# A change to a kernel

A Trainium2 kernel in Tile for eight cores. Each change is traced through the code before it is run; then its result is given, and at the end why.

## The inputs

From the reference program:

~~~python
D_MODEL = 1024
BATCH = 1
SEQ = 1024
DEPTH = 2
D_PLE = 256
N_MIXERS = 2
GDN_HEADS = 8
GDN_DK = 128
GDN_DV = 128
GDN_CONV = 4
GDN_CHUNK = 64
GDN_QK = GDN_HEADS * GDN_DK
GDN_V = GDN_HEADS * GDN_DV
GDN_IN = 2 * GDN_QK + 2 * GDN_V + 2 * GDN_HEADS
FOX_HEADS = 16
FOX_DH = 64
FOX_BLOCK = 128
FOX_W = FOX_HEADS * FOX_DH
FOX_IN = 4 * FOX_W + FOX_HEADS
N_GDN = (DEPTH + 1) // 2
N_FOX = DEPTH // 2
DN_ALPHA = (2 * DEPTH) ** 0.25
DN_BETA = (8 * DEPTH) ** -0.25
LN_EPS = 1e-5
RMS_EPS = 1e-6
kernel_name = 'hybrid_gdn_fox_deepnorm_ple'
F32 = jnp.float32
_drawn_inputs = setup_float32
def setup_float32(seed: int = 0) -> dict:
    key = jax.random.key(0)
    ks = jax.random.split(key, 20)
    nrm = jax.random.normal
    x = nrm(ks[0], (BATCH, SEQ, D_MODEL), F32)
    p = nrm(ks[1], (DEPTH, BATCH, SEQ, D_PLE), F32)
    ln_g = 1.0 + 0.02 * nrm(ks[2], (DEPTH, D_MODEL), F32)
    ln_b = 0.02 * nrm(ks[3], (DEPTH, D_MODEL), F32)
    ple_w_gate = nrm(ks[4], (DEPTH, D_MODEL, D_MODEL), F32) * D_MODEL ** -0.5
    ple_w_proj = nrm(ks[5], (DEPTH, D_PLE, D_MODEL), F32) * D_PLE ** -0.5
    gdn_w_in = nrm(ks[6], (N_GDN, D_MODEL, GDN_IN), F32) * D_MODEL ** -0.5
    gdn_conv_w = nrm(ks[7], (N_GDN, GDN_CONV, 2 * GDN_QK + GDN_V), F32) * GDN_CONV ** -0.5
    gdn_a_log = jnp.log(jax.random.uniform(ks[8], (N_GDN, GDN_HEADS), F32, 1.0, 16.0))
    dt = jnp.exp(jax.random.uniform(ks[9], (N_GDN, GDN_HEADS), F32, np.log(1e-3), np.log(1e-1)))
    gdn_dt_bias = dt + jnp.log(-jnp.expm1(-dt))
    gdn_norm_g = 1.0 + 0.02 * nrm(ks[10], (N_GDN, GDN_DV), F32)
    gdn_w_out = nrm(ks[11], (N_GDN, GDN_V, D_MODEL), F32) * (GDN_V ** -0.5) * DN_BETA
    fox_w_in = nrm(ks[12], (N_FOX, D_MODEL, FOX_IN), F32) * D_MODEL ** -0.5
    fox_b_f = jax.random.uniform(ks[13], (N_FOX, FOX_HEADS), F32, 1.0, 5.0)
    fox_q_norm_g = 1.0 + 0.02 * nrm(ks[14], (N_FOX, FOX_DH), F32)
    fox_k_norm_g = 1.0 + 0.02 * nrm(ks[15], (N_FOX, FOX_DH), F32)
    fox_w_out = nrm(ks[16], (N_FOX, FOX_W, D_MODEL), F32) * (FOX_W ** -0.5) * DN_BETA
    return {'x': x, 'p': p, 'ln_g': ln_g, 'ln_b': ln_b, 'ple_w_gate': ple_w_gate,
            'ple_w_proj': ple_w_proj, 'gdn_w_in': gdn_w_in, 'gdn_conv_w': gdn_conv_w,
            'gdn_a_log': gdn_a_log, 'gdn_dt_bias': gdn_dt_bias, 'gdn_norm_g': gdn_norm_g,
            'gdn_w_out': gdn_w_out, 'fox_w_in': fox_w_in, 'fox_b_f': fox_b_f,
            'fox_q_norm_g': fox_q_norm_g, 'fox_k_norm_g': fox_k_norm_g, 'fox_w_out': fox_w_out}
def setup_float32(seed=0):
    import zlib
    import numpy as np
    out = dict(_drawn_inputs(seed))
    spreads = {}
    factors = {'gdn_norm_g': 8.0, 'fox_q_norm_g': 8.0, 'fox_k_norm_g': 8.0}
    for name, (base, spread) in spreads.items():
        noise = np.random.default_rng([zlib.crc32(name.encode()), seed]).standard_normal(out[name].shape)
        drawn = base * np.exp(spread * noise) if base else spread * noise
        out[name] = __import__('jax').numpy.asarray(drawn.astype(out[name].dtype))
    for name, factor in factors.items():
        out[name] = (out[name] * factor).astype(out[name].dtype)
    return out
def setup_inputs():
    return {k: jnp.asarray(v).astype(jnp.bfloat16) for k, v in setup_float32(0).items()}
~~~

## The kernel

This version passes the check below. Parts that the changes do not touch are left out, as marked.

~~~python
import numpy as np
import ml_dtypes
from concourse import mybir
import concourse.bass as bass
from concourse.replica_groups import get_cc_xor_peer_info
BF = mybir.dt.bfloat16
F32 = mybir.dt.float32
AF = mybir.ActivationFunctionType
OP = mybir.AluOpType
AX = mybir.AxisListType
ALPHA = 4.0 ** 0.25
BIG = 1e30
GROUPS = [list(range(8))]
STAGE = 99
def input_shard_spec():
    return {}
def _odd(m, s, par):
    return m.reshape(128, 128 // (2 * s), 2, s)[:, :, par, :].reshape(128, 64)
def _consts():
    p = np.arange(128)
    r, c = p[:, None], p[None, :]
    full = [np.eye(128),
# ... lines 23 to 39 left out
    cb = np.concatenate(full, 1).astype(ml_dtypes.bfloat16)
# ... lines 41 to 46 left out
def kernel(tc, ins, outs):
    nc = tc.nc
    V, A, P, T, SY = nc.vector, nc.scalar, nc.gpsimd, nc.tensor, nc.sync
# ... lines 50 to 58 left out
    NCB = cb_np.shape[1] // 128
    x = ins["x"][0]
    gw = ins["gdn_w_in"][0]
    def bcl(ap, n=128):
        return ap.unsqueeze(2).broadcast_to([ap.shape[0], ap.shape[1], n])
    def bcm(ap, n):
        return ap.unsqueeze(1).broadcast_to([128, n, 128])
    with tc.sbuf_pool(name="main", bufs=1) as mp:
        cb = mp.tile([128, NCB, 128], BF, name="cb")
        ch = mp.tile([128, 8, 64], BF, name="ch")
        cf = mp.tile([128, 2, 128], F32, name="cf")
        ident = cb[:, 0, :]
        triu, ones = cf[:, 0, :], cf[:, 1, :]
        xown = mp.tile([128, 1024], BF, name="xown")
        oT = mp.tile([128, 8, 128], BF, name="oT")
        oR = mp.tile([128, 8, 128], BF, name="oR")
        wout = mp.tile([128, 8, 1024], BF, name="wout")
        wgate = mp.tile([128, 8, 1024], BF, name="wgate")
        fwqk = mp.tile([128, 8, 2064], BF, name="fwqk")
        lng = mp.tile([128, 2, 1024], BF, name="lng")
        lnb = mp.tile([128, 2, 1024], BF, name="lnb")
        gbb = mp.tile([128, 32], BF, name="gbb")
        uwc = mp.tile([128, 8, 2], BF, name="uwc")
        uwr = mp.tile([2, 1024], BF, name="uwr")
        gbr = mp.tile([32, 128], BF, name="gbr")
        gbc = mp.tile([128, 32], F32, name="gbc")
        ppj = mp.tile([128, 2, 1024], BF, name="ppj")
        fwv = mp.tile([128, 8, 1024], BF, name="fwv")
        pown = mp.tile([128, 2, 256], BF, name="pown")
        pT = mp.tile([128, 4, 128], BF, name="pT")
        x2 = mp.tile([128, 1024], BF, name="x2")
        x2T = mp.tile([128, 8, 128], BF, name="x2T")
        mhalf = mp.tile([128, 16], F32, name="mhalf")
        P.memset(mhalf[:], -0.5)
        mtmp = mp.tile([128, 1], F32, name="mtmp")
        epst = mp.tile([128, 2], F32, name="epst")
        P.memset(epst[:, 0:1], 1e-6)
        P.memset(epst[:, 1:2], 1e-5)
        def rsqa(dst, src, e, scale=1.0):
            s_i = A.activation(dst, src, AF.Sqrt, scale=scale, bias=epst[:, e:e + 1])
            V.reciprocal(dst, dst)
            return s_i
        rsv = []
        def rsq(dst, src, eps, scale=1.0):
            n = src.shape[1]
            rsv.append(V.tensor_scalar(out=dst, in0=src, scalar1=scale, scalar2=eps, op0=OP.mult, op1=OP.add))
            return P.tensor_tensor(out=dst, in0=dst, in1=mhalf[:, 0:n], op=OP.pow)
        def ln_rows(l, pst, after):
            gv = gbb[:].rearrange("p (l a k) -> p l a k", l=2, a=2)
            up = pst([128, 8, 2], F32)
            for m in range(8):
                for k in range(8):
                    T.matmul(up[:, m, :], lhsT=wgate[:, k, m * 128:(m + 1) * 128], rhs=gv[:, l, :, k], start=k == 0, stop=k == 7)
            with tc.issue_after(after.ins):
                V.tensor_copy(uwc[:], up[:])
        def ln_rows2(pst):
            ut = pst([2, 8, 128], BF)
            for m in range(8):
                T.transpose(ut[:, m, :], uwc[:, m, :], ident)
            V.tensor_copy(uwr[:], ut[:].rearrange("p m c -> p (m c)"))
        with tc.sbuf_pool(name="gdn", bufs=1) as gp, tc.psum_pool(name="psA", bufs=2) as pa:
            def PA(tag, shape, dt=F32):
                return pa.tile(shape, dt, tag=tag, name="pa_" + tag, bufs=2)
            xn = wout
            xT = gp.tile([128, 8, 1024], BF, name="xT")
            wz = gp.tile([128, 8, 128], BF, name="wz")
            wba = gp.tile([128, 8, 16], BF, name="wba")
            wba2 = gp.tile([128, 8, 2], BF, name="wba2")
            wqkv = gp.tile([128, 3, 8, 128], BF, name="wqkv")
            cwr = gp.tile([12, 128], BF, name="cwr")
            sel = gp.tile([24, 8, 128], BF, name="sel")
            alog = gp.tile([128, 1], BF, name="alog")
            dtb = gp.tile([128, 1], BF, name="dtb")
            ngc = gp.tile([128, 1], BF, name="ngc")
            ngf = gp.tile([128, 1], F32, name="ngf")
            wz0 = gp.tile([128, 256], BF, name="wz0")
            wproj = gp.tile([128, 4, 1024], BF, name="wproj")
            V.memset(wz0[:], 0.0)
            gwv = gw.rearrange("(k p) c -> p k c", p=128)
            def ldw(g):
                SY.dma_start(out=wqkv[:, g], in_=gwv[:, :, bass.ds(pid * 128 + g * 1024, 128)])
            def ldx(b):
                SY.dma_start(out=xn[:, b, :], in_=x[b * 128:(b + 1) * 128, :])
# ... lines 142 to 174 left out
            dg = gp.tile([128, 12, 128], BF, name="dg")
            cwT = gp.tile([128, 12], F32, name="cwT")
            hT = gp.tile([128, 3, 1028], BF, name="hT")
            for g in range(3):
                V.memset(hT[:, g, 0:3], 0.0)
            qkv = [gp.tile([128, 8, 128], BF, name=n) for n in ("qs", "ks", "vs")]
            ba = gp.tile([128, 8, 2], F32, name="ba")
            A.activation(mtmp[:], mhalf[:, 0:1], AF.Exp)
            def warm0(n, tag):
                w_ = PA(tag, [128, 256])
                for _ in range(n):
                    T.matmul(w_[:], lhsT=wz0[:, 0:128], rhs=wz0[:], start=True, stop=True)
            Rt = gp.tile([128, 8, 128], BF, name="Rt")
            Tt = gp.tile([128, 8, 128], BF, name="Tt")
            Xs = [gp.tile([128, 8, 128], BF, name=f"Xs{i}") for i in range(5)]
            def xpose(b):
                tp = PA(("x", "r")[b % 2], [128, 8, 128], BF)
                for k in range(8):
                    t_i = T.transpose(tp[:, k, :], xn[:, b, k * 128:(k + 1) * 128], ident)
                if b % 2 == 0:
                    V.tensor_copy(xT[:, :, b * 128:(b + 1) * 128], tp[:])
                else:
                    A.copy(xT[:, :, b * 128:(b + 1) * 128], tp[:])
                return t_i
            def proj_in(g, b0, nb, tag="pj", after=None):
                n = nb * 128
                hp = PA(tag, [128, n])
# ... lines 202 to 211 left out
            DT = gp.tile([128, 8, 128], F32, name="DT")
# ... lines 213 to 258 left out
            yy = gp.tile([128, 8, 2], F32, name="yy")
            ay = gp.tile([128, 8, 2], F32, name="ay")
            nea = gp.tile([128, 1], F32, name="nea")
            go = gp.tile([128, 8], F32, name="go")
            lbt = gp.tile([128, 8], F32, name="lbt")
            bo = gp.tile([128, 8], F32, name="bo")
            Gc = gp.tile([128, 8], F32, name="Gc")
            nGc = gp.tile([128, 8], F32, name="nGc")
            Gb = gp.tile([128, 8], F32, name="Gb")
            eG = gp.tile([128, 8, 2], F32, name="eG")
            eGd = gp.tile([128, 8], F32, name="eGd")
            beG = gp.tile([128, 8], F32, name="beG")
            glast = gp.tile([128, 8], F32, name="glast")
            Gs = gp.tile([128, 3, 8], BF, name="Gs")
            Gr = gp.tile([128, 8], F32, name="Gr")
            G24 = gp.tile([24, 128], BF, name="G24")
            DN = gp.tile([128, 8, 128], F32, name="DN")
            dgl = gp.tile([128, 8, 128], BF, name="dgl")
# ... lines 277 to 325 left out
            ss = gp.tile([128, 2, 8], F32, name="ss")
            kT = gp.tile([128, 8, 128], BF, name="kT")
            qT = gp.tile([128, 8, 128], BF, name="qT")
            kda = gp.tile([128, 8, 2, 128], BF, name="kda")
            vkb = gp.tile([128, 8, 2, 128], BF, name="vkb")
            Lb = gp.tile([128, 8, 128], BF, name="Lb")
            X6 = gp.tile([128, 8, 64], BF, name="X6")
            uw = hT[:].rearrange("p g t -> p (g t)")[:, 0:2048].rearrange("p (c a n) -> p c a n", a=2, n=128)
            AQ = wqkv[:, 0:2].rearrange("p a k n -> p (a k n)").rearrange("p (c a n) -> p c a n", a=2, n=128)
            sq2 = gp.tile([128, 2, 128], BF, name="sq2")
            szg = gp.tile([128, 8, 128], BF, name="szg")
            V.tensor_copy(ngf[:], ngc[:])
            pk = []
            def sumsq(h):
                c0 = h * 4
                cs = slice(c0, c0 + 4)
                for b in range(4):
                    V.tensor_tensor_reduce(out=Lb[:, c0 + b, :], in0=qkv[1][:, c0 + b, :], in1=qkv[1][:, c0 + b, :], scale=1.0, scalar=0.0,
                                           op0=OP.mult, op1=OP.add, accum_out=ss[:, 1, c0 + b:c0 + b + 1])
                pk.append(rsq(ss[:, 1, cs], ss[:, 1, cs], 4e-6))
# ... lines 346 to 360 left out
            def prep_q(h):
# ... lines 362 to 376 left out
                with tc.issue_after(pk[1].ins):
                    P.tensor_tensor(out=vkb[:, cs, 1, :], in0=k_, in1=bcl(beG[:, cs]), op=OP.mult)
                    P.tensor_tensor(out=vkb[:, cs, 0, :], in0=v_, in1=bcl(bo[:, cs]), op=OP.mult)
                    P.tensor_tensor(out=kda[:, cs, 0, :], in0=k_, in1=bcl(eGd[:, cs]), op=OP.mult)
            def par(ap, s, q):
                return ap.rearrange("p (n two s) -> p n two s", two=2, s=s)[:, :, q, :]
            def par2(t, cs, s, q):
                return t[:, cs, :].rearrange("p c (n two s) -> p c n two s", two=2, s=s)[:, :, :, q, :]
            def c4(ap, s):
                return ap.rearrange("p c (n s) -> p c n s", s=s)
            def bch(lev, s):
                return ch[:, lev, :].rearrange("p (n s) -> p n s", s=s).unsqueeze(1).broadcast_to([128, 4, 64 // s, s])
            def invert(g, lev):
# ... lines 390 to 402 left out
                if lev < 6:
                    X = Xs[lev - 1]
# ... lines 405 to 423 left out
            def mats(g):
                c0 = g * 2
                cs = slice(c0, c0 + 2)
                zp = PA("x", [128, 2, 256])
                for b in range(2):
                    T.matmul(zp[:, b, :], lhsT=Rt[:, c0 + b, :], rhs=vkb[:, c0 + b].rearrange("p a b -> p (a b)"), start=True, stop=True)
                A.copy(uw[:, cs].rearrange("p c a b -> p c (a b)"), zp[:])
                ap_ = PA("r", [128, 2, 2, 128])
                for b in range(2):
                    T.matmul(ap_[:, b, :, :], lhsT=uw[:, c0 + b, 1, :], rhs=kda[:, c0 + b, :, :], start=True, stop=False)
                    T.matmul(ap_[:, b, 1, :], lhsT=qkv[0][:, c0 + b, :], rhs=dgl[:, c0 + b, :], start=False, stop=True)
                V.tensor_copy(AQ[:, cs].rearrange("p c a b -> p (c a b)"), ap_[:].rearrange("p c a b -> p (c a b)"))
            Sb = [gp.tile([128, 128], BF, name=f"Sb{i}") for i in range(8)]
            oss = gp.tile([128, 8], F32, name="oss")
            ob = gp.tile([128, 8, 128], BF, name="ob")
            osq = gp.tile([128, 2, 128], BF, name="osq")
            def chain(c):
                sp = PA("t", [128, 128])
                T.matmul(sp[:], lhsT=kda[:, c, 0, :], rhs=uw[:, c, 0, :], start=True, stop=c == 0)
                if c > 0:
                    T.matmul(sp[:], lhsT=AQ[:, c, 0, :], rhs=Sb[c][:], start=False, stop=True)
                if c == 0:
                    V.tensor_copy(Sb[1][:], sp[:])
                else:
                    V.scalar_tensor_tensor(out=Sb[c + 1][:], in0=Sb[c][:], scalar=eG[:, c, 0:1], in1=sp[:], op0=OP.mult, op1=OP.add)
            def outs1(cl, tag):
                n = len(cl)
                op_ = PA(tag, [128, n, 128])
                for b, c in enumerate(cl):
                    T.matmul(op_[:, b, :], lhsT=kda[:, c, 1, :], rhs=uw[:, c, 0, :], start=True, stop=c == 0)
                    if c > 0:
                        mm = T.matmul(op_[:, b, :], lhsT=AQ[:, c, 1, :], rhs=Sb[c][:], start=False, stop=True)
                cs = slice(cl[0], cl[0] + n)
                for b, c in enumerate(cl):
                    a_i = A.activation(osq[:, b, :], op_[:, b, :], AF.Square, accum_out=oss[:, c:c + 1])
                p_i = rsq(oss[:, cs], oss[:, cs], 1e-6, 1.0 / 128)
                return cl, op_, mm, a_i, p_i, rsv[-1]
            def outs2(st_, tag2, after):
                cl, op_ = st_[:2]
                n = len(cl)
                cs = slice(cl[0], cl[0] + n)
                for b, c in enumerate(cl):
                    with tc.issue_after(after[b].ins):
                        V.scalar_tensor_tensor(out=ob[:, c, :], in0=op_[:, b, :], scalar=oss[:, c:c + 1], in1=szg[:, c, :], op0=OP.mult, op1=OP.mult)
                tp = PA(tag2, [128, n, 128], BF)
                for b, c in enumerate(cl):
                    t_i = T.transpose(tp[:, b, :], ob[:, c, :], ident)
                return t_i, V.tensor_scalar(out=oT[:, cs, :], in0=tp[:], scalar1=ngf[:], scalar2=None, op0=OP.mult)
# ... lines 472 to 555 left out
        def tail(l, xres, xo, wp, PT, done, pieces):
            xp = wp.tile([128, 1024], BF, name="xp")
            st = wp.tile([128, 2, 6], F32, name="st")
            mv = wp.tile([128, 2], F32, name="mv")
            ve = wp.tile([128, 1], F32, name="ve")
            rs = wp.tile([128, 1], F32, name="rs")
            hrs = wp.tile([128, 1], F32, name="hrs")
            ms = wp.tile([128, 2], BF, name="ms")
            msT = wp.tile([2, 128], BF, name="msT")
            nn = wp.tile([128, 1024], BF, name="nn")
            th = wp.tile([128, 1024], BF, name="th")
            xT_ = wp.tile([128, 8, 128], BF, name="xT_")
# ... lines 568 to 598 left out
            for q in range(pieces):
# ... lines 600 to 603 left out
                T.matmul(gpz[:], lhsT=msT[:], rhs=uwr[:, qs], start=False, stop=True)
                A.activation(th[:, qs], gpz[:], AF.Tanh, scale=hrs[:])
                V.tensor_tensor(out=th[:, qs], in0=th[:, qs], in1=ppj[:, l, qs], op=OP.mult)
                V.tensor_tensor(out=xo[:, qs], in0=nn[:, qs], in1=th[:, qs], op=OP.add)
                done(q)
            return rs_i
        with tc.sbuf_pool(name="fox", bufs=1, reuse_waits="tile") as fp:
            fwz = fp.tile([128, 8, 1024], BF, name="fwz")
            bfb = fp.tile([128, 16], BF, name="bfb")
            gc = fp.tile([128, 2], BF, name="gc")
            gcol = fp.tile([128, 1], F32, name="gcol")
            QK = fp.tile([128, 2, 8, 2, 128], BF, name="QK")
            with tc.psum_pool(name="psB", bufs=2) as pb:
                def PB(tag, shape, dt=F32):
                    return pb.tile(shape, dt, tag=tag, name="pb_" + tag, bufs={"pj": 6, "tp": 2}[tag])
                with tc.sbuf_pool(name="t0", bufs=1, reuse_waits="tile") as wp:
                    V.tensor_copy(fwz[:, :, 0:1], oR[:, :, 0:1])
                    for k in range(8):
                        SY.dma_start(out=fwz[:, k, :], in_=fwd[:, k, 3072:4096])
                    def to_x2T(hf):
                        tp = PB("tp", [128, 4, 128], BF)
                        for k in range(4):
                            T.transpose(tp[:, k, :], x2[:, hf * 512 + k * 128:hf * 512 + (k + 1) * 128], ident)
                        V.tensor_copy(x2T[:, hf * 4:hf * 4 + 4, :], tp[:])
                    rs_i = tail(0, xown, x2, wp, PB, to_x2T, 2)
                P_after = tc.issue_after(rs_i.ins)
                with P_after:
                    P.memset(QK[64:128], 0.0)
                SY.dma_start(out=bfb[:], in_=ins["fox_b_f"][0].partition_broadcast(128))
                for hh in range(2):
# ... lines 634 to 636 left out
                for h in range(2):
                    SY.dma_start(out=QK[64:68, h, :, 0, :], in_=qr_d[:, h * 1024:(h + 1) * 1024].rearrange("a (b c) -> a b c", c=128))
                lfsnd = fp.tile([128, 8, 6], BF, name="lfsnd")
                lfr = fp.tile([128, 8, 6], BF, name="lfr")
                vs_ = fp.tile([128, 8, 130], BF, name="vsend")
                vr = fp.tile([128, 8, 130], BF, name="vrecv")
                zsnd = fp.tile([128, 8, 128], BF, name="zsnd")
                zr = fp.tile([128, 8, 128], BF, name="zr")
                qkT = fp.tile([128, 8, 2, 128], BF, name="qkT")
                with tc.issue_after(rs_i.ins):
                    P.memset(vs_[:], 2.0)
                plast = [None]
                def proj(w, c0, n):
                    p_ = PB("pj", [128, n])
                    for k in range(8):
                        plast[0] = T.matmul(p_[:], lhsT=x2T[:, k, :], rhs=w[:, k, c0:c0 + n], start=k == 0, stop=k == 7)
                    return p_
                fy = fp.tile([128, 16], F32, name="fy")
                fa = fp.tile([128, 16], F32, name="fa")
                lfs = fp.tile([128, 8, 2], F32, name="lfs")
                fss = fp.tile([128, 2, 16], F32, name="fss")
                fsq = fp.tile([128, 2, 16, 64], BF, name="fsq")
                fn = fp.tile([128, 2, 16, 64], BF, name="fn")
                lf = fp.tile([128, 2, 8], F32, name="lf")
                pre = fp.tile([128, 2, 8], F32, name="pre")
                nch = fp.tile([128, 16], F32, name="nch")
                auxk = fp.tile([128, 16, 68], BF, name="auxk")
                auxq = fp.tile([128, 16, 68], BF, name="auxq")
                with tc.issue_after(rs_i.ins):
                    P.memset(pre[:], 0.0)
                    for a_ in (auxk, auxq):
                        P.memset(a_[:], 0.0)
                    P.memset(auxk[:, :, 64:65], 1.0)
                    aq_i = P.memset(auxq[:, :, 65:68], 1.0)
                og = fp.tile([128, 8, 1024], BF, name="og")
                with tc.issue_after(aq_i.ins):
                    for r_ in range(1, 8):
                        P.memset(og[:, r_, :], 0.0)
                zt = fp.tile([128, 2, 512], F32, name="zt")
                def zgate(hf, p_):
                    A.activation(zt[:, hf, :], p_[:], AF.Tanh, scale=0.5)
                    V.scalar_tensor_tensor(out=zsnd[:, hf * 4:hf * 4 + 4, :].rearrange("p a b -> p (a b)"), in0=zt[:, hf, :], scalar=1.0,
                                           in1=p_[:], op0=OP.add, op1=OP.mult)
                def qk_proj(qk, after):
                    for hf in range(2):
                        hs = slice(hf * 8, hf * 8 + 8)
                        p_ = proj(fwqk, qk * 1024 + hf * 512, 512)
                        p3 = p_[:].rearrange("p (h d) -> p h d", d=64)
                        with tc.issue_after(fln_i.ins):
                            A.activation(fsq[:, qk, hs, :], p3, AF.Square)
                        with tc.issue_after(after.ins):
                            V.tensor_reduce(out=fss[:, qk, hs], in_=fsq[:, qk, hs, :], axis=AX.X, op=OP.add)
                        s_i = rsqa(fss[:, qk, hs], fss[:, qk, hs], 0, 1.0 / 64)
                        fi = V.tensor_tensor(out=fn[:, qk, hs, :], in0=p3, in1=bcl(fss[:, qk, hs], 64), op=OP.mult)
                        tp = PB("tp", [128, 4, 128], BF)
                        for j in range(4):
                            T.transpose(tp[:, j, :], fn[:, qk, hf * 8 + 2 * j:hf * 8 + 2 * j + 2, :].rearrange("p a b -> p (a b)"), ident)
                        if qk == 0:
                            c_i = A.activation(qkT[:, hf * 4:hf * 4 + 4, qk, :], tp[:], AF.Identity, scale=gcol[:])
                        else:
                            c_i = A.copy(qkT[:, hf * 4:hf * 4 + 4, qk, :], tp[:])
                    return fi, s_i, c_i
                with tc.collective(replica_groups=GROUPS, shared_outs=[lfr[:], QK[0:64], vr[:]], sems=3) as cc:
                    r0, r1, r2 = cc.sems
                    fps = proj(fwqk, 2048, 16)
                    V.tensor_tensor(out=fy[:], in0=fps[:], in1=bfb[:], op=OP.add)
                    A.activation(fa[:], fy[:], AF.Abs)
                    A.activation(fa[:], fa[:], AF.Exp, scale=-1.0)
                    fln_i = A.activation(fa[:], fa[:], AF.Ln, bias=1.0)
                    V.scalar_tensor_tensor(out=lfs[:].rearrange("p a b -> p (a b)"), in0=fy[:], scalar=0.0, in1=fa[:], op0=OP.min, op1=OP.subtract)
                    for i in range(3):
                        lf_i = V.tensor_copy(lfsnd[:, :, 2 * i:2 * i + 2], lfs[:])
                        if i < 2:
                            V.tensor_tensor(out=lfs[:], in0=lfs[:], in1=lfsnd[:, :, 2 * i:2 * i + 2], op=OP.subtract)
                    i0 = cc.remote_dma_broadcast_einops(lfr[:], lfsnd[:], remote_sem=r0, rearrange="R P S F -> S P R F")
                    cc.wait_inc(r0, i0, acquire=[lfr[:]])
                    qk_proj(0, lf_i)
                    fn_i, s_i, c_i = qk_proj(1, lf_i)
                    with tc.issue_after(s_i.ins):
                        A.activation(mtmp[:], mhalf[:, 0:1], AF.Exp)
                    for hf in range(2):
                        p_ = proj(fwv, hf * 512, 512)
                        v_i = plast[0]
                        p4 = p_[:].rearrange("p (j a d) -> p j a d", a=2, d=64)
                        with tc.issue_after(c_i.ins):
                            A.copy(vs_[:].rearrange("p j (a d) -> p j a d", a=2)[:, hf * 4:hf * 4 + 4, :, 0:64], p4)
                    i1 = 0
                    for h in range(2):
                        i1 += cc.remote_dma_broadcast_einops(QK[0:64, h].rearrange("p b q t -> p b (q t)"), qkT[h * 64:h * 64 + 64].rearrange("p b q t -> p b (q t)"), remote_sem=r1, rearrange="R P S F -> S P R F")
                    cc.wait_inc(r1, i1, acquire=[QK[0:64]])
                    lfv = lf[:].rearrange("p h b -> p b h")
                    with tc.issue_after(fn_i.ins):
                        V.tensor_tensor(out=lfv, in0=lfr[:, :, 4:6], in1=lfr[:, :, 2:4], op=OP.add)
                    V.tensor_tensor(out=lfv, in0=lfv, in1=lfr[:, :, 0:2], op=OP.add)
                    for h in range(2):
                        V.tensor_tensor_scan(out=pre[:, h, 1:8], data0=ones[:, 0:7], data1=lf[:, h, 0:7], initial=0.0, op0=OP.mult, op1=OP.add)
                    cps = PB("tp", [128, 16])
                    with tc.issue_after(v_i.ins):
                        T.matmul(cps[:], lhsT=triu, rhs=lf[:].rearrange("p h b -> p (h b)"), start=True, stop=False)
                    cps_i = T.matmul(cps[:], lhsT=ones, rhs=pre[:].rearrange("p h b -> p (h b)"), start=False, stop=True)
                    V.tensor_scalar(out=nch[:], in0=cps[:], scalar1=-1.0, scalar2=None, op0=OP.mult)
                    for i in range(3):
                        ax_i = V.tensor_copy(auxk[:, :, 65 + i], nch[:])
                        if i < 2:
                            V.tensor_tensor(out=nch[:], in0=nch[:], in1=auxk[:, :, 65 + i], op=OP.subtract)
                    zp0 = PB("pj", [128, 512])
                    with tc.issue_after(cps_i.ins):
                        for k in range(4):
                            z_i = T.matmul(zp0[:], lhsT=x2T[:, k, :], rhs=fwz[:, k, 0:512], start=k == 0, stop=False)
                    for h in range(2):
                        tp = PB("tp", [68, 8, 128], BF)
                        for b in range(8):
                            with tc.issue_after(z_i.ins):
                                aux_i = T.transpose(tp[:, b, :], auxk[:, h * 8 + b, :], ident)
                        if h:
                            A.copy(QK[64:68, h, :, 1, :], tp[64:68, :, :])
                        else:
                            cc_i = V.tensor_copy(QK[64:68, h, :, 1, :], tp[64:68, :, :])
                    with tc.issue_after(aux_i.ins):
                        for k in range(4, 8):
                            zz_i = T.matmul(zp0[:], lhsT=x2T[:, k, :], rhs=fwz[:, k, 0:512], start=False, stop=k == 7)
                    with tc.issue_after(cc_i.ins):
                        zgate(0, zp0)
                    i2 = cc.remote_dma_broadcast_einops(vr[:], vs_[:], remote_sem=r2, rearrange="R P S F -> S P R F")
                    cc.wait_inc(r2, i2, acquire=[vr[:]])
            for k in range(8):
                SY.dma_start(out=wgate[:, k, :], in_=ins["ple_w_gate"][1][k * 128:(k + 1) * 128, :])
            ob1 = fp.tile([128, 8, 128], BF, name="ob1")
            ob2 = fp.tile([128, 8, 128], BF, name="ob2")
            units = [[(0, 7)], [(1, 7)], [(0, 0), (0, 6)], [(1, 0), (1, 6)], [(0, 1), (0, 5)], [(1, 1), (1, 5)],
                     [(0, 2), (0, 4)], [(1, 2), (1, 4)], [(0, 3), (1, 3)]]
            with tc.sbuf_pool(name="att", bufs=6) as ap, tc.psum_pool(name="psC", bufs=1, reuse_waits="tile") as pc:
                def PC(tag, shape, bufs, dt=F32):
                    return pc.tile(shape, dt, tag=tag, name="pc_" + tag, bufs=bufs)
                def pass1(u):
                    sp = PC("s1", [128, 8, 128], 2)
                    i0 = 0
                    for h, tb in units[u]:
                        for g0 in range(i0 // 4, (i0 + tb) // 4 + 1):
                            a, b = max(i0, g0 * 4), min(i0 + tb + 1, g0 * 4 + 4)
                            last = b == i0 + tb + 1
                            T.matmul(sp[:, a:b, :], lhsT=QK[:, h, tb, 0, :], rhs=QK[:, h, a - i0:b - i0, 1, :], start=True, stop=not last)
                            if last:
                                m_i = T.matmul(sp[:, b - 1, :], lhsT=ident, rhs=cb[:, 3, :], start=False, stop=True)
                        i0 += tb + 1
                    i0 = 0
                    for h, tb in units[u]:
                        r_i = V.tensor_reduce(out=auxq[:, h * 8 + tb, 64:65], in_=sp[:, i0:i0 + tb + 1, :].rearrange("p a b -> p (a b)"), axis=AX.X, op=OP.max, negate=True)
                        i0 += tb + 1
                    m = len(units[u])
                    tq = PC("tq", [68, 2, 128], 1, BF)
                    for i, (h, tb) in enumerate(units[u]):
                        T.transpose(tq[:, i, :], auxq[:, h * 8 + tb, :], ident)
                    (h0, t0), (h1, t1) = units[u][0], units[u][-1]
                    if m == 1:
                        dst = QK[64:68, h0, t0:t0 + 1, 0, :]
                    elif h0 == h1:
                        dst = QK[64:68, h0, t0:t1 + 1:t1 - t0, 0, :]
                    else:
                        dst = QK[64:68, 0:2, t0, 0, :]
                    A.copy(dst, tq[64:68, 0:m, :])
                    return m_i, r_i
                def pass2(u):
                    flat = [(i, h, tb, sb) for i, (h, tb) in enumerate(units[u]) for sb in range(tb + 1)]
                    po = PC("po", [128, 2, 65], 1)
                    pts = []
                    for bk in range(2):
                        sp = PC("s2", [128, 4, 128], 2)
                        for j, (i, h, tb, sb) in enumerate(flat[bk * 4:bk * 4 + 4]):
                            T.matmul(sp[:, j, :], lhsT=QK[:, h, sb, 1, :], rhs=QK[:, h, tb, 0, :], start=True, stop=sb != tb)
                            if sb == tb:
                                T.matmul(sp[:, j, :], lhsT=ident, rhs=cb[:, 1, :], start=False, stop=True)
                        pt = ap.tile([128, 4, 128], BF, name="pt")
                        A.activation(pt[:], sp[:], AF.Exp)
                        pts.append(pt)
                    for n, (i, h, tb, sb) in enumerate(flat):
                        T.matmul(po[:, i, :], lhsT=pts[n // 4][:, n % 4, :], rhs=vr[:, sb, h * 65:h * 65 + 65], start=sb == 0, stop=sb == tb)
                    m = len(units[u])
                    rl = ap.tile([128, 2], F32, name="rl")
                    last = V.reciprocal(rl[:, 0:m].unsqueeze(2), po[:, 0:m, 64:65])
                    for i, (h, tb) in enumerate(units[u]):
                        if u == 8 or (i == 0 and u > 3):
                            last = V.scalar_tensor_tensor(out=ob2[:, tb, h * 64:h * 64 + 64], in0=po[:, i, 0:64], scalar=rl[:, i:i + 1],
                                                          in1=zr[:, tb, h * 64:h * 64 + 64], op0=OP.mult, op1=OP.mult)
                            continue
                        A.activation(ob1[:, tb, h * 64:h * 64 + 64], po[:, i, 0:64], AF.Identity, scale=rl[:, i:i + 1])
                        P.tensor_tensor(out=ob2[:, tb, h * 64:h * 64 + 64], in0=ob1[:, tb, h * 64:h * 64 + 64], in1=zr[:, tb, h * 64:h * 64 + 64], op=OP.mult)
                    return last
                def to_oT(tbs):
                    tp = PC("s1", [128, 8, 128], 2, BF)
                    for tb in tbs:
                        T.transpose(tp[:, tb, :], ob2[:, tb, :], ident)
                    for a, b in ((0, 3), (4, 8)) if len(tbs) > 1 else ((3, 4),):
                        (V.tensor_copy if a == 3 else A.copy)(oT[:, a:b, :], tp[:, a:b, :])
                U = len(units)
                for s in range(U + 3):
                    last = pass2(s - 3) if s > 3 else None
                    if s == U + 1:
                        to_oT([0, 1, 2, 4, 5, 6, 7])
                    if s < U:
                        if last is None or s == 3:
                            p_i = pass1(s)
                        else:
                            with tc.issue_after(last.ins):
                                pass1(s)
                    if s == 0:
                        zp1 = PC("po", [128, 512], 1)
                    if 1 <= s <= 3:
                        for k in ((0, 1, 2), (3, 4), (5, 6, 7))[s - 1]:
                            with tc.issue_after(p_i[0].ins):
                                T.matmul(zp1[:], lhsT=x2T[:, k, :], rhs=fwz[:, k, 512:1024], start=k == 0, stop=k == 7)
                    if s == 2:
                        p2_i = p_i
                    if s == 3:
                        with tc.issue_after(p2_i[1].ins):
                            zgate(1, zp1)
                        with tc.collective(replica_groups=GROUPS, shared_outs=[zr[:]], sems=1) as cc:
                            (r3,) = cc.sems
                            i3 = cc.remote_dma_broadcast_einops(zr[:], zsnd[:], remote_sem=r3, rearrange="R P S F -> S P R F")
                            cc.wait_inc(r3, i3, acquire=[zr[:]])
                        last = pass2(0)
                        P.tensor_copy(wout[:, :, 0:1], zr[:, :, 0:1])
                        for k in range(8):
                            SY.dma_start(out=wout[:, k, :], in_=ins["fox_w_out"][0][k * 128:(k + 1) * 128, :])
                to_oT([3])
            with tc.collective(replica_groups=GROUPS, shared_outs=[oR[:]], sems=1) as cc:
                (r,) = cc.sems
                inc = cc.remote_dma_broadcast_einops(oR[:], oT[:], remote_sem=r, rearrange="R P S F -> S P R F")
                cc.wait_inc(r, inc, acquire=[oR[:]])
            with tc.sbuf_pool(name="fin", bufs=1, reuse_waits="tile") as wp, tc.psum_pool(name="psD", bufs=2, reuse_waits="tile") as pd:
                def PD(tag, shape, dt=F32):
                    return pd.tile(shape, dt, tag=tag, name="pd_" + tag, bufs={"pj": 4, "tp": 2}[tag])
                x3 = wp.tile([128, 1024], BF, name="x3")
                ln_rows(1, lambda sh, dt: PD("pj", sh, dt), last)
                ln_rows2(lambda sh, dt: PD("pj", sh, dt))
                wd = PD("pj", [128, 512])
                for _ in range(2):
                    T.matmul(wd[:], lhsT=ident, rhs=lng[:, 0, 0:512], start=True, stop=True)
                tail(1, x2, x3, wp, PD, lambda q: None, 4)
                hs = [slice(q * 256, (q + 1) * 256) for q in range(4)]
                with tc.collective(replica_groups=GROUPS, shared_outs=[og[:]], sems=4) as cc:
                    for arm in tc.SwitchCoreId([mybir.EngineType.Pool], n=128):
                        r = arm.logical % 8
                        if r:
                            to = get_cc_xor_peer_info(arm.logical, r)
                            for hf in range(4):
                                cc.remote_dma(og[:, r, hs[hf]], x3[:, hs[hf]], remote_sem=cc.sems[hf], pid=to.peer_pid,
                                              routing_id=to.peer_routing_id, dma_engine_mask=to.peer_dma_mask)
                        else:
                            cc.wait_entry_barrier(synchronizes=[og[:]])
                            inc = sum(bin(get_cc_xor_peer_info(arm.logical + q, q).peer_dma_mask).count("1") for q in range(1, 8))
# ... lines 888 to 893 left out
~~~

## The check

Each version is built for the chip and then run in the instruction-level simulator with its race detector on. The run must end, and the outputs must be finite and agree with the reference within bounds. A version can fail by a data race, a semaphore race, a deadlock, NaN or inf, wrong values, a read of memory that it has not written, or a refusal by the build. The simulator fills memory that was never written with NaN and refuses most reads of bytes that still belong to an earlier tile. Tile gives a tile its slot at its first write; tiles of one tag take their slots in the order in which the code first writes them, while other ready work may be reordered; a deadlock over slots is found when the kernel is built.

## Change 1, to the kernel above

~~~diff
--- before.py
+++ after.py
@@ -673,10 +673,12 @@
                     for r_ in range(1, 8):
                         P.memset(og[:, r_, :], 0.0)
                 zt = fp.tile([128, 2, 512], F32, name="zt")
-                def zgate(hf, p_):
-                    A.activation(zt[:, hf, :], p_[:], AF.Tanh, scale=0.5)
-                    V.scalar_tensor_tensor(out=zsnd[:, hf * 4:hf * 4 + 4, :].rearrange("p a b -> p (a b)"), in0=zt[:, hf, :], scalar=1.0,
-                                           in1=p_[:], op0=OP.add, op1=OP.mult)
+                zc = fp.tile([128, 2, 512], F32, name="zc")
+                def zgate(hf, p_, sq):
+                    sq(lambda: A.activation(zt[:, hf, :], p_[:], AF.Tanh, scale=0.5))
+                    sq(lambda: A.copy(zc[:, hf, :], p_[:]))
+                    P.tensor_tensor(out=zt[:, hf, :], in0=zt[:, hf, :], in1=zc[:, hf, :], op=OP.mult)
+                    P.tensor_tensor(out=zsnd[:, hf * 4:hf * 4 + 4, :].rearrange("p a b -> p (a b)"), in0=zt[:, hf, :], in1=zc[:, hf, :], op=OP.add)
                 def qk_proj(qk, after):
                     for hf in range(2):
                         hs = slice(hf * 8, hf * 8 + 8)
@@ -755,8 +757,7 @@
                     with tc.issue_after(aux_i.ins):
                         for k in range(4, 8):
                             zz_i = T.matmul(zp0[:], lhsT=x2T[:, k, :], rhs=fwz[:, k, 0:512], start=False, stop=k == 7)
-                    with tc.issue_after(cc_i.ins):
-                        zgate(0, zp0)
+                    zgate(0, zp0, lambda f: f())
                     i2 = cc.remote_dma_broadcast_einops(vr[:], vs_[:], remote_sem=r2, rearrange="R P S F -> S P R F")
                     cc.wait_inc(r2, i2, acquire=[vr[:]])
             for k in range(8):
@@ -768,25 +769,37 @@
             with tc.sbuf_pool(name="att", bufs=6) as ap, tc.psum_pool(name="psC", bufs=1, reuse_waits="tile") as pc:
                 def PC(tag, shape, bufs, dt=F32):
                     return pc.tile(shape, dt, tag=tag, name="pc_" + tag, bufs=bufs)
-                def pass1(u):
-                    sp = PC("s1", [128, 8, 128], 2)
+                last = {}
+                def seq(eng, f):
+                    if eng in last:
+                        with tc.issue_after(last[eng].ins):
+                            last[eng] = f()
+                    else:
+                        last[eng] = f()
+                U = len(units)
+                s1t, s2t, ptt, pot = {}, {}, {}, {}
+                flat = [[(i, h, tb, sb) for i, (h, tb) in enumerate(u_) for sb in range(tb + 1)] for u_ in units]
+                def S1(u):
+                    sp = s1t[u] = PC("s1", [128, 8, 128], 2)
                     i0 = 0
                     for h, tb in units[u]:
                         for g0 in range(i0 // 4, (i0 + tb) // 4 + 1):
                             a, b = max(i0, g0 * 4), min(i0 + tb + 1, g0 * 4 + 4)
-                            last = b == i0 + tb + 1
-                            T.matmul(sp[:, a:b, :], lhsT=QK[:, h, tb, 0, :], rhs=QK[:, h, a - i0:b - i0, 1, :], start=True, stop=not last)
-                            if last:
-                                m_i = T.matmul(sp[:, b - 1, :], lhsT=ident, rhs=cb[:, 3, :], start=False, stop=True)
+                            end = b == i0 + tb + 1
+                            seq("T", lambda: T.matmul(sp[:, a:b, :], lhsT=QK[:, h, tb, 0, :], rhs=QK[:, h, a - i0:b - i0, 1, :], start=True, stop=not end))
+                            if end:
+                                seq("T", lambda: T.matmul(sp[:, b - 1, :], lhsT=ident, rhs=cb[:, 3, :], start=False, stop=True))
                         i0 += tb + 1
+                def RED(u):
                     i0 = 0
                     for h, tb in units[u]:
-                        r_i = V.tensor_reduce(out=auxq[:, h * 8 + tb, 64:65], in_=sp[:, i0:i0 + tb + 1, :].rearrange("p a b -> p (a b)"), axis=AX.X, op=OP.max, negate=True)
+                        seq("V", lambda: V.tensor_reduce(out=auxq[:, h * 8 + tb, 64:65], in_=s1t[u][:, i0:i0 + tb + 1, :].rearrange("p a b -> p (a b)"), axis=AX.X, op=OP.max, negate=True))
                         i0 += tb + 1
+                def TQ(u):
                     m = len(units[u])
                     tq = PC("tq", [68, 2, 128], 1, BF)
                     for i, (h, tb) in enumerate(units[u]):
-                        T.transpose(tq[:, i, :], auxq[:, h * 8 + tb, :], ident)
+                        seq("T", lambda: T.transpose(tq[:, i, :], auxq[:, h * 8 + tb, :], ident))
                     (h0, t0), (h1, t1) = units[u][0], units[u][-1]
                     if m == 1:
                         dst = QK[64:68, h0, t0:t0 + 1, 0, :]
@@ -794,71 +807,89 @@
                         dst = QK[64:68, h0, t0:t1 + 1:t1 - t0, 0, :]
                     else:
                         dst = QK[64:68, 0:2, t0, 0, :]
-                    A.copy(dst, tq[64:68, 0:m, :])
-                    return m_i, r_i
-                def pass2(u):
-                    flat = [(i, h, tb, sb) for i, (h, tb) in enumerate(units[u]) for sb in range(tb + 1)]
-                    po = PC("po", [128, 2, 65], 1)
-                    pts = []
-                    for bk in range(2):
-                        sp = PC("s2", [128, 4, 128], 2)
-                        for j, (i, h, tb, sb) in enumerate(flat[bk * 4:bk * 4 + 4]):
-                            T.matmul(sp[:, j, :], lhsT=QK[:, h, sb, 1, :], rhs=QK[:, h, tb, 0, :], start=True, stop=sb != tb)
-                            if sb == tb:
-                                T.matmul(sp[:, j, :], lhsT=ident, rhs=cb[:, 1, :], start=False, stop=True)
-                        pt = ap.tile([128, 4, 128], BF, name="pt")
-                        A.activation(pt[:], sp[:], AF.Exp)
-                        pts.append(pt)
-                    for n, (i, h, tb, sb) in enumerate(flat):
-                        T.matmul(po[:, i, :], lhsT=pts[n // 4][:, n % 4, :], rhs=vr[:, sb, h * 65:h * 65 + 65], start=sb == 0, stop=sb == tb)
+                    seq("A", lambda: A.copy(dst, tq[64:68, 0:m, :]))
+                def S2(u, bk):
+                    sp = PC("s2", [128, 4, 128], 2)
+                    s2t[u, bk] = sp
+                    for j, (i, h, tb, sb) in enumerate(flat[u][bk * 4:bk * 4 + 4]):
+                        seq("T", lambda: T.matmul(sp[:, j, :], lhsT=QK[:, h, sb, 1, :], rhs=QK[:, h, tb, 0, :], start=True, stop=sb != tb))
+                        if sb == tb:
+                            seq("T", lambda: T.matmul(sp[:, j, :], lhsT=ident, rhs=cb[:, 1, :], start=False, stop=True))
+                def EXP(u, bk):
+                    pt = ptt[u, bk] = ap.tile([128, 4, 128], BF, name="pt")
+                    seq("A", lambda: A.activation(pt[:], s2t[u, bk][:], AF.Exp))
+                def PV(u):
+                    po = pot[u] = PC("po", [128, 2, 65], 1)
+                    for n, (i, h, tb, sb) in enumerate(flat[u]):
+                        seq("T", lambda: T.matmul(po[:, i, :], lhsT=ptt[u, n // 4][:, n % 4, :], rhs=vr[:, sb, h * 65:h * 65 + 65], start=sb == 0, stop=sb == tb))
+                def on_dve(u, i):
+                    return u >= U - 2 or (i == 0 and u > 3)
+                rls = {}
+                def RL(u):
+                    po = pot[u]
                     m = len(units[u])
-                    rl = ap.tile([128, 2], F32, name="rl")
-                    last = V.reciprocal(rl[:, 0:m].unsqueeze(2), po[:, 0:m, 64:65])
+                    rl = rls[u] = ap.tile([128, 2], F32, name="rl")
+                    seq("V", lambda: V.reciprocal(rl[:, 0:m].unsqueeze(2), po[:, 0:m, 64:65]))
                     for i, (h, tb) in enumerate(units[u]):
-                        if u == 8 or (i == 0 and u > 3):
-                            last = V.scalar_tensor_tensor(out=ob2[:, tb, h * 64:h * 64 + 64], in0=po[:, i, 0:64], scalar=rl[:, i:i + 1],
-                                                          in1=zr[:, tb, h * 64:h * 64 + 64], op0=OP.mult, op1=OP.mult)
-                            continue
-                        A.activation(ob1[:, tb, h * 64:h * 64 + 64], po[:, i, 0:64], AF.Identity, scale=rl[:, i:i + 1])
-                        P.tensor_tensor(out=ob2[:, tb, h * 64:h * 64 + 64], in0=ob1[:, tb, h * 64:h * 64 + 64], in1=zr[:, tb, h * 64:h * 64 + 64], op=OP.mult)
-                    return last
+                        if on_dve(u, i):
+                            seq("V", lambda: V.scalar_tensor_tensor(out=ob2[:, tb, h * 64:h * 64 + 64], in0=po[:, i, 0:64], scalar=rl[:, i:i + 1],
+                                                                    in1=zr[:, tb, h * 64:h * 64 + 64], op0=OP.mult, op1=OP.mult))
+                def OB(u):
+                    for i, (h, tb) in enumerate(units[u]):
+                        if not on_dve(u, i):
+                            seq("A", lambda: A.activation(ob1[:, tb, h * 64:h * 64 + 64], pot[u][:, i, 0:64], AF.Identity, scale=rls[u][:, i:i + 1]))
+                            P.tensor_tensor(out=ob2[:, tb, h * 64:h * 64 + 64], in0=ob1[:, tb, h * 64:h * 64 + 64], in1=zr[:, tb, h * 64:h * 64 + 64], op=OP.mult)
                 def to_oT(tbs):
                     tp = PC("s1", [128, 8, 128], 2, BF)
                     for tb in tbs:
-                        T.transpose(tp[:, tb, :], ob2[:, tb, :], ident)
+                        seq("T", lambda: T.transpose(tp[:, tb, :], ob2[:, tb, :], ident))
                     for a, b in ((0, 3), (4, 8)) if len(tbs) > 1 else ((3, 4),):
-                        (V.tensor_copy if a == 3 else A.copy)(oT[:, a:b, :], tp[:, a:b, :])
-                U = len(units)
-                for s in range(U + 3):
-                    last = pass2(s - 3) if s > 3 else None
-                    if s == U + 1:
+                        if a == 3:
+                            seq("V", lambda: V.tensor_copy(oT[:, a:b, :], tp[:, a:b, :]))
+                        else:
+                            seq("A", lambda: A.copy(oT[:, a:b, :], tp[:, a:b, :]))
+                def zmm(ks):
+                    for k in ks:
+                        seq("T", lambda: T.matmul(zp1[:], lhsT=x2T[:, k, :], rhs=fwz[:, k, 512:1024], start=k == 0, stop=k == 7))
+                S1(0)
+                S1(1)
+                RED(0)
+                zp1 = PC("po", [128, 512], 1)
+                zmm((0, 1, 2))
+                for s in range(U + 1):
+                    if s + 1 < U:
+                        RED(s + 1)
+                    if s < U:
+                        TQ(s)
+                    if s + 2 < U:
+                        S1(s + 2)
+                    if s < 2:
+                        zmm(((3, 4, 5), (6, 7))[s])
+                    if s == 1:
+                        zgate(1, zp1, lambda f: seq("A", f))
+                    if s == U:
                         to_oT([0, 1, 2, 4, 5, 6, 7])
+                    if s > 0:
+                        PV(s - 1)
                     if s < U:
-                        if last is None or s == 3:
-                            p_i = pass1(s)
-                        else:
-                            with tc.issue_after(last.ins):
-                                pass1(s)
-                    if s == 0:
-                        zp1 = PC("po", [128, 512], 1)
-                    if 1 <= s <= 3:
-                        for k in ((0, 1, 2), (3, 4), (5, 6, 7))[s - 1]:
-                            with tc.issue_after(p_i[0].ins):
-                                T.matmul(zp1[:], lhsT=x2T[:, k, :], rhs=fwz[:, k, 512:1024], start=k == 0, stop=k == 7)
-                    if s == 2:
-                        p2_i = p_i
-                    if s == 3:
-                        with tc.issue_after(p2_i[1].ins):
-                            zgate(1, zp1)
+                        S2(s, 0)
+                        S2(s, 1)
+                        EXP(s, 0)
+                    if s > 0:
+                        RL(s - 1)
+                        OB(s - 1)
+                    if s < U:
+                        EXP(s, 1)
+                    if s == 1:
                         with tc.collective(replica_groups=GROUPS, shared_outs=[zr[:]], sems=1) as cc:
                             (r3,) = cc.sems
                             i3 = cc.remote_dma_broadcast_einops(zr[:], zsnd[:], remote_sem=r3, rearrange="R P S F -> S P R F")
                             cc.wait_inc(r3, i3, acquire=[zr[:]])
-                        last = pass2(0)
                         P.tensor_copy(wout[:, :, 0:1], zr[:, :, 0:1])
                         for k in range(8):
                             SY.dma_start(out=wout[:, k, :], in_=ins["fox_w_out"][0][k * 128:(k + 1) * 128, :])
                 to_oT([3])
+                last = last["V"]
             with tc.collective(replica_groups=GROUPS, shared_outs=[oR[:]], sems=1) as cc:
                 (r,) = cc.sems
                 inc = cc.remote_dma_broadcast_einops(oR[:], oT[:], remote_sem=r, rearrange="R P S F -> S P R F")
~~~

### Trace

1. Hunks, in diff order.
 a. `zgate(hf, p_, sq)`: new tile `zc` [128,2,512] F32 (4096 B per partition) in pool "fox"; ScalarE does the Tanh and a copy out of PSUM, GpSimd does a product and a sum into `zsnd`.
 b. The call `zgate(0, zp0, lambda f: f())` loses its `issue_after(cc_i.ins)`.
 c. `seq(eng, f)` chains each engine's instructions through the dict `last`; `pass1` becomes `S1`, `RED`, `TQ`, with tags "s1" (2 slots) and "tq" (1).
 d. `pass2` becomes `S2`, `EXP`, `PV`, `RL`, `OB`, with tags "s2" (2), "po" (1), "pt" and "rl" (6 each).
 e. New loop `for s in range(U + 1)`; the collective into `zr` moves to the end of trip s=1; `last = last["V"]` follows the loop.

2. zgate's algebra and operands. The old form was (tanh + 1) * p. The new form is zt = tanh * zc, then zt + zc, with zc = p: the same value. GpSimd has no PSUM port, as the Trainium skill's page on PSUM states; both `P.tensor_tensor` lines read only `zt` and `zc`, which are SBUF. `zc[:, hf, :]` is written by `A.copy(zc[:, hf, :], p_[:])` before either read, and both halves hf=0 and hf=1 are used. The 4-byte inputs and BF output have 512 elements each side (4 x 128). Legal and equal.

3. Space. `zc` adds 4096 B. Printed fox tiles come to about 78.9 KB with it, the printed main tiles to about 111.4 KB before `cb`, and "fin" to about 10.7 KB: about 201 KB plus `cb`, against about 212,800 B usable. `NCB` comes from lines left out, so no exact total can be formed; no overrun is shown.

4. PSUM in "psC": s1 is 8*128*4 = 4096 B, two banks, times 2 slots = 4; s2 is one bank times 2 = 2; tq 1; po 1. Total 8 banks. Shapes and slot counts are unchanged.

5. Names. `end` replaces the local `last`, so the dict is not shadowed inside `S1`. The lambdas run inside `seq` at once, so late binding of loop variables does no harm. `last["V"]` is a VectorE instruction, suiting `ln_rows(1, ..., last)`. Closed.

6. Slot order, suspicion: do the engine chains deadlock? Before the loop TensorE has S1(0), S1(1), zmm(0,1,2). Trip s=0: RED(1), TQ(0), S1(2), zmm(3,4,5), S2(0,0), S2(0,1), with ScalarE's TQ copy, EXP(0,0), EXP(0,1). S1(2) needs slot 0 of "s1", released by RED(0), which is earlier on VectorE. TQ(0) needs only RED(0).
 Trip s=1: RED(2); TQ(1) needs the one "tq" slot, freed by the copy of trip 0; S1(3) needs RED(1); zmm(6,7) finishes zp1; zgate(1) reads zp1 on ScalarE; PV(0) takes "po" after those two ScalarE reads. ScalarE's chain up to zgate is TQ(0)'s copy, EXP(0,0), EXP(0,1), TQ(1)'s copy; none waits on PV(0). S2(1,0) and S2(1,1) need EXP(0,0) and EXP(0,1), both earlier.
 Middle trip s=5: PV(4) needs "po" from unit 3, freed by RL(3) and OB(3) in trip 4. No cycle.
 Last trip s=9: to_oT's "s1" tile needs RED(7)'s release, long past; it transposes `ob2` blocks 0,1,2,4..7, whose units 0..7 had their RL/OB by s=8. Unit 8 ((0,3),(1,3)) has RL(8) at s=9, before `to_oT([3])`. No deadlock here.

7. Data for the attention products. S2(s,·) reads row block QK[64:68] written by TQ(s)'s `A.copy` in the same trip, earlier in program order. RED(s) precedes TQ(s): RED(0) before the loop, RED(s+1) in trip s. `pt` has 6 slots and two live units need 4. `vr` is acquired by `cc.wait_inc(r2, i2, acquire=[vr[:]])` before the loop. Closed.

8. The gate `zr`: who writes it before the first read? The only printed writer of `zr` is the collective with `shared_outs=[zr[:]]`, after which `cc.wait_inc(r3, i3, acquire=[zr[:]])` makes it readable. The Pool memsets cover `mhalf`, `epst`, `QK`, `vs_`, `pre`, `auxk`, `auxq`, `og`; none names `zr`.
 Trip s=1 in code order: RED(2), TQ(1), S1(3), zmm, zgate(1), PV(0), S2(1,0), S2(1,1), EXP(1,0), then `if s > 0: RL(s - 1); OB(s - 1)`, then EXP(1,1), and only then `if s == 1:` with the collective.
 OB(0): unit 0 is [(0,7)]; `on_dve(0, 0)` is `0 >= 7 or (True and 0 > 3)` = False, so the else branch runs: `P.tensor_tensor(out=ob2[:, 7, 0:64], ..., in1=zr[:, 7, 0:64])`. This read is traced before any write of `zr`.

9. Can reordering rescue it? Dependencies follow the traced accesses: a read traced first gives the later collective a write-after-read on `zr`, not the reverse. The old loop called `last = pass2(0)` after `cc.wait_inc`, so that unit's product read acquired data; the new code puts OB(0) ahead. Nothing places OB(0) after the collective.

10. Consequence. At that read `zr` has no slot by a first write and no bytes of its own; the memory is either unfilled (NaN) or what "t0" tiles or earlier pools left. The product would also put the wrong data in `ob2[:, 7, 0:64]`, which `to_oT` transposes at s=9 and nothing rewrites, since (0,7) is in unit 0 only. Units 1 and later run OB from s=2, after the collective, and are correct.

11. Remaining: the `P.tensor_copy(wout[:, :, 0:1], zr[:, :, 0:1])` follows the acquire and still gates the `wout` loads. Removing `issue_after(cc_i.ins)` only loosens an order hint; data dependencies on zp0 remain.

12. Weighing. Slots, banks, engine legality and algebra close. One fault is certain on every schedule: OB(0) consumes `zr` one statement group before the collective that fills it. The forecast is a read of memory never written for that tile; NaN in the output would be its later face, should the read itself be allowed through.

Verdict before the run: it reads memory that it has not written, or goes out of bounds (chance of passing: 3 in 100).

### Result

The version read memory that it had not written, or went out of bounds.

~~~text
concourse.bass_interp.WorkerFailure: Worker process crashed during simulation: 1 (exit code 1), 2 (exit code 1), 3 (exit code 1), 4 (exit code 1), 5 (exit code 1), 6 (exit code 1), 7 (exit code 1), 8 (exit code 1)
Worker 1 raised RuntimeError: Attempt to read data for sbuf tensor zr_1505 (id: 117) accessed memory that's potentially conflicting with
- wproj_147 (line 135, id: 43)
(The other workers' errors are in this exception's `raised`, and on stderr.)
~~~

## Trying a fix

Steps 8 and 9 found it: `zr_1505` (id 117) is read by OB(0) before any write gives it a slot, so its bytes still belong to `wproj_147` (line 135, id 43). The repair must trace the collective before OB(0) yet after zgate(1), keeping ScalarE's new order.

~~~diff
--- before.py
+++ after.py
@@ -868,4 +868,11 @@
                     if s == 1:
                         zgate(1, zp1, lambda f: seq("A", f))
+                        with tc.collective(replica_groups=GROUPS, shared_outs=[zr[:]], sems=1) as cc:
+                            (r3,) = cc.sems
+                            i3 = cc.remote_dma_broadcast_einops(zr[:], zsnd[:], remote_sem=r3, rearrange="R P S F -> S P R F")
+                            cc.wait_inc(r3, i3, acquire=[zr[:]])
+                        P.tensor_copy(wout[:, :, 0:1], zr[:, :, 0:1])
+                        for k in range(8):
+                            SY.dma_start(out=wout[:, k, :], in_=ins["fox_w_out"][0][k * 128:(k + 1) * 128, :])
                     if s == U:
                         to_oT([0, 1, 2, 4, 5, 6, 7])
@@ -881,12 +888,4 @@
                     if s < U:
                         EXP(s, 1)
-                    if s == 1:
-                        with tc.collective(replica_groups=GROUPS, shared_outs=[zr[:]], sems=1) as cc:
-                            (r3,) = cc.sems
-                            i3 = cc.remote_dma_broadcast_einops(zr[:], zsnd[:], remote_sem=r3, rearrange="R P S F -> S P R F")
-                            cc.wait_inc(r3, i3, acquire=[zr[:]])
-                        P.tensor_copy(wout[:, :, 0:1], zr[:, :, 0:1])
-                        for k in range(8):
-                            SY.dma_start(out=wout[:, k, :], in_=ins["fox_w_out"][0][k * 128:(k + 1) * 128, :])
                 to_oT([3])
                 last = last["V"]
~~~

Both halves of `zsnd` are written before the moved collective, and OB(0)'s product now follows its acquire, so it waits for r3. The slot waits on "s1", "s2", "tq" and "po" still point to earlier code, and no tile is added. The remaining risk is a fault the first one hid: the space total with `zc`, whose exact sum rests on left-out lines, or a race around the two collectives. Neither is visible in the printed lines. Chance of passing: 88 in 100.

The patched version passed the check.

The run confirms that the read of `zr` was the fault and that no second one hid behind it; the patched version was not run on a chip. The patch cures it: OB(0)'s product now waits for r3's count. It gives up only the late place of the collective, with the `wout` copy and loads that follow it. The two hunks are one move, and the split stages, the chains and `zc` stay.

## Why change 1 failed

Of this core's accesses to `zr`, only those coded after `cc.wait_inc(r3, i3, acquire=[zr[:]])` wait for its count; the call itself holds no engine. Before the change, `last = pass2(0)` stood after that line, which protected the first product. A chip would be harmed too (not run): OB(0) would multiply by stale bytes, and `ob2[:, 7, 0:64]` is never rewritten.

The trace in hindsight. Step 8 decided it, with the right cause, and step 9 follows correctly from it.

Step 10 left open "either unfilled (NaN) or what "t0" tiles or earlier pools left"; the message settles it as `wproj`, from the earlier "gdn" pool.

Step 10's "Units 1 and later run OB from s=2" stands: `OB(s - 1)` at s=2 is unit 1, coded after the collective.

Step 6's deadlock doubt is settled by the patched version's pass, which keeps the same tags and chains and moves only the collective with the `wout` copy and loads that follow it. Step 3's total rested on left-out `NCB`; that pass settles the space too.

To carry over. When a loop is split into stages or a collective is moved, check that every read that needs its received data, for the earliest unit too, is coded after the `cc.wait_inc` that acquires the buffer, since of this core's accesses to that buffer only the later ones wait.
